# A change to a kernel

A Trainium2 kernel in raw Bass. Each change is traced through the code before it is run; then its result is given, and at the end why.

## The inputs

From the reference program:

~~~python
D_MODEL = 1024
BATCH = 1
SEQ = 2048
DEPTH = 2
CHUNK = 64
N_A_LAYERS = DEPTH // 2
N_B_LAYERS = DEPTH - N_A_LAYERS
RET_HEADS = D_MODEL // 256
RET_QK_DIM = D_MODEL // RET_HEADS
RET_V_DIM = 2 * D_MODEL // RET_HEADS
RET_WIDTH = RET_HEADS * RET_V_DIM
RET_IN = 2 * D_MODEL + 2 * RET_WIDTH
ROPE_BASE = 10000.0
SWA_HEADS = 16
SWA_KV_HEADS = 4
SWA_GROUP = SWA_HEADS // SWA_KV_HEADS
SWA_HEAD_DIM = D_MODEL // SWA_HEADS
SWA_WIDTH = SWA_HEADS * SWA_HEAD_DIM
SWA_IN = 2 * SWA_WIDTH
KV_WIDTH = 2 * SWA_KV_HEADS * SWA_HEAD_DIM
WINDOW = 128
WINDOW_CHUNKS = WINDOW // CHUNK
BAND = WINDOW_CHUNKS * CHUNK
REL_BUCKETS = 32
REL_MAX_DIST = 128
DN_ALPHA = (2 * DEPTH) ** 0.25
DN_BETA = (8 * DEPTH) ** -0.25
LN_EPS = 1e-5
GN_EPS = 1e-5
NEG_INF = -1e30
kernel_name = "yoco_retention_swa_sink_hybrid"
_drawn_inputs = setup_inputs
def setup_inputs(seed: int = 0) -> dict:
    key = jax.random.key(seed)
    ks = jax.random.split(key, 10)
    x = jax.random.normal(ks[0], (BATCH, SEQ, D_MODEL), jnp.float32)
    ret_w_in = jax.random.normal(ks[1], (N_A_LAYERS, D_MODEL, RET_IN), jnp.float32) * D_MODEL ** -0.5
    ret_w_out = jax.random.normal(ks[2], (N_A_LAYERS, RET_WIDTH, D_MODEL), jnp.float32) * (RET_WIDTH ** -0.5 * DN_BETA)
    swa_w_in = jax.random.normal(ks[3], (N_B_LAYERS, D_MODEL, SWA_IN), jnp.float32) * D_MODEL ** -0.5
    swa_w_out = jax.random.normal(ks[4], (N_B_LAYERS, SWA_WIDTH, D_MODEL), jnp.float32) * (SWA_WIDTH ** -0.5 * DN_BETA)
    swa_w_kv = jax.random.normal(ks[5], (D_MODEL, KV_WIDTH), jnp.float32) * D_MODEL ** -0.5
    swa_sinks = jax.random.normal(ks[6], (N_B_LAYERS, SWA_HEADS), jnp.float32) * 0.5
    rel_bias_table = jax.random.normal(ks[7], (REL_BUCKETS, SWA_HEADS), jnp.float32) * 0.5
    ln_gain = 1.0 + 0.02 * jax.random.normal(ks[8], (DEPTH, D_MODEL), jnp.float32)
    ln_bias = 0.02 * jax.random.normal(ks[9], (DEPTH, D_MODEL), jnp.float32)
    return {"x": x, "ret_w_in": ret_w_in, "ret_w_out": ret_w_out, "swa_w_in": swa_w_in,
            "swa_w_out": swa_w_out, "swa_w_kv": swa_w_kv, "swa_sinks": swa_sinks,
            "rel_bias_table": rel_bias_table, "ln_gain": ln_gain, "ln_bias": ln_bias}
def setup_inputs(seed=0):
    import zlib
    import numpy as np
    out = dict(_drawn_inputs(seed))
    spreads = {}
    factors = {'swa_sinks': 35.358, 'rel_bias_table': 4.176}
    for name, (base, spread) in spreads.items():
        noise = np.random.default_rng([zlib.crc32(name.encode()), seed]).standard_normal(out[name].shape)
        drawn = base * np.exp(spread * noise) if base else spread * noise
        out[name] = __import__('jax').numpy.asarray(drawn.astype(out[name].dtype))
    for name, factor in factors.items():
        out[name] = (out[name] * factor).astype(out[name].dtype)
    return out
~~~

## The kernel

This version passes the check below. Parts that the changes do not touch are left out, as marked.

~~~python
from contextlib import ExitStack
import numpy as np
import concourse.bass as bass
from concourse import mybir
ALU = mybir.AluOpType
ACT = mybir.ActivationFunctionType
AX = mybir.AxisListType
F32 = mybir.dt.float32
F32R = mybir.dt.float32r
P = 128
D = 1024
SEQ = 2048
SB = 512
HT = SB // 2
NS = SEQ // SB
NT = SB // P
KD = D // P
RH, RQ, RV = 4, 256, 512
RW = RH * RV
CHUNK = 64
NCH = SB // CHUNK
HEADS, KVH, HD = 16, 4, 64
KVC = KVH * HD
# ... lines 24 to 41 left out
PAIRS = []
# ... lines 43 to 53 left out
VG = 4
RO, KV = 72, 100
Q0, Q1, G0, G1, SO = 104, 108, 112, 116, 120
# ... lines 57 to 72 left out
def prior(s, p, m):
    c = m // 2
    n = FILLS[c].index(p)
    in_turn = PAIRS[FILLS[c][n - 1]][0] != "kv"
    return 2 * (s * len(FILLS[c]) + n) - int(in_turn and m % 2 == 0)
# ... lines 78 to 83 left out
AHEAD, LOAD_AHEAD = 3, 4
# ... lines 85 to 91 left out
def ahead(g, n=AHEAD):
    return REAL[RING[g] + n] if g in RING and RING[g] + n < len(REAL) else NS * NP
def before(g, n):
    return REAL[RING[g] - n] if RING[g] >= n else -1
def plain(s, p):
    return s < PLAIN_BLOCKS and p in PLAIN
def plain_head(H):
    return H % RH == 0 and H // RH < PLAIN_BLOCKS
# ... lines 100 to 103 left out
LOADED, SPLITS = [], []
for _g in range(NS * NP):
    LOADED.append(0 if vacant(_g) else (LOADED[before(_g, LS)] if RING[_g] >= LS else 0) + 16 * loads(_g))
    SPLITS.append((SPLITS[-1] if SPLITS else 0) + (not vacant(_g)))
def n_state(n):
# ... lines 109 to 127 stand in the diff
NU = len(UNITS)
STEPS = NU + 3
# ... lines 130 to 150 left out
def build(nc, a):
    with ExitStack() as ctx:
        base = [(nc.sbuf_base + 31) // 32 * 32]
        def at(name, shape, off, dt=F32):
            return nc.alloc_sbuf_tensor_at(name, shape, dt, offset=off)
        def reserve(nbytes):
            off = base[0]
# ... lines 158 to 162 left out
        KB = 1024
        X = reserve(64 * KB)
# ... lines 165 to 171 left out
        vt = at("vt", [P, NT, KVC], X + 29 * KB)
# ... lines 173 to 175 left out
        R = reserve(32 * KB)
# ... lines 177 to 195 left out
        W = reserve(LS * 4 * KB)
        stage = at("stage", [P, LS, 2, 512], W)
        w_lo = at("w_lo", [P, LS, 2, 512], W, F32R)
        Z = reserve(16 * KB)
        v_raw = at("v_raw", [P, NT, RV], Z)
        v_lo = at("v_lo", [P, NT, RV], Z, F32R)
        v_hi = at("v_hi", [P, NT, RV], Z + 8 * KB, F32R)
        r_out = at("r_out", [P, NT, RV], Z + 8 * KB)
        z = at("z", [P, NT, D], Z)
# ... lines 205 to 211 stand in the diff
        onehot = at("onehot", [BUCKETS, NREL], G + 1 * KB)
        brow = sb("brow", [HEADS, NREL])
        state = sb("state", [P, 2, 2, RV])
        QT, KT = reserve(4 * KB), reserve(4 * KB)
        qrT = at("qrT", [P, 2, SB], QT)
        krT = at("krT", [P, 2, SB], KT)
        sum_hi = [at(f"sum_hi{i}", [P, 4, HT], off, F32R) for i, off in enumerate((QT, KT))]
        KK = reserve(4 * KB)
# ... lines 220 to 245 left out
        accs = ctx.enter_context(nc.psum_tensor("accs", [P, 4, 512], F32))
        acc = [accs[:, m, :] for m in range(4)]
        bank = [None] * 4 + [ctx.enter_context(nc.psum_tensor(f"bank{i}", [P, 512], F32)) for i in range(4, 8)]
        def signal(name):
            return ctx.enter_context(nc.semaphore(name))
        w_loaded = [signal(f"w_loaded{i}") for i in range(LS)]
        w_hi_made, w_split, products = signal("w_hi_made"), signal("w_split"), signal("products")
        x_free, y_free = signal("x_free"), signal("y_free")
        acc_free = [x_free, x_free, y_free, y_free]
        rope_loaded = signal("rope_loaded")
        x_loaded = [signal(f"x_loaded{w}") for w in range(4)]
        res_loaded = [signal(f"res_loaded{t}") for t in range(NT)]
        gb_loaded, kv_moved = signal("gb_loaded"), signal("kv_moved")
        stored = [signal(f"stored{i}") for i in range(2)]
# ... lines 260 to 267 stand in the diff
        sums_stored = [signal(f"sums_stored{i}") for i in range(2)]
        t_made = signal("t_made")
# ... lines 270 to 274 left out
        x1_turned, x1_hi_made, x1_split = signal("x1_turned"), signal("x1_hi_made"), signal("x1_split")
# ... lines 276 to 284 left out
        ln_dve, ln_pool = signal("ln_dve"), signal("ln_pool")
# ... lines 286 to 295 left out
        bias_made, bias_copied, bias_spread = signal("bias_made"), signal("bias_copied"), signal("bias_spread")
# ... lines 297 to 308 left out
        REP = CHUNK * NREL
# ... lines 310 to 313 left out
        def wait_stored(eng, n):
            eng.wait_ge(t_stored[T_BUF[n]], 16 * T_NTH[n])
# ... lines 316 to 337 left out
        def bias_band(j, kvh):
            off = (4 * kvh + 2 * j) * REP + CHUNK - 1
# ... lines 340 to 342 left out
        def x_part(s, u, i):
# ... lines 344 to 386 left out
        def _(sp):
# ... lines 388 to 408 left out
            def store(s, t):
                sp.wait_ge(ln_dve, 8 * s + NT + t + 1)
# ... lines 411 to 440 left out
            for s in range(NS):
                for p in range(NP):
                    load_pair(ahead(s * NP + p, LOAD_AHEAD))
                    to_load = s + 1 if p >= SO else s
                    if 0 < to_load < NS and p in SUM_LOADS:
                        n = SUM_LOADS[p]
                        sp.wait_ge(products, used(to_load * NP - 1 if p < SO else s * NP + (SO + 9 if n == 0 else SO + 7)))
# ... lines 448 to 475 left out
                    if p in (RO + 10, RO + 12):
                        t = 2 + (p - RO - 10) // 2
                        sp.wait_ge(turned, 16 * (s + 1))
                        sp.dma_start(z[:, t, :], x_rows[s * SB + t * P:s * SB + (t + 1) * P, :])\
                            .then_inc(res_loaded[t], 16)
# ... lines 481 to 486 stand in the diff
                        if s == 0:
                            sp.wait_ge(bias_spread, 16)
# ... lines 489 to 491 left out
                                             bias_band(i, kvh)).then_inc(bias_loaded, 16)
# ... lines 493 to 498 stand in the diff
                        for m in range(4):
                            sp.wait_ge(acc_free[m], emptied(s, KV, m))
                        sp.wait_ge(carried, s + 1)
                        lo, hi = slice(0, CHUNK), slice(CHUNK, P)
                        for src, dst, par in ((lo, hi, 0), (hi, lo, 1)):
                            sp.dma_start(kT[dst, par:KVH:2, CHUNK:], kT[src, par:KVH:2, CHUNK:]).then_inc(kv_moved, 16)
                        sp.dma_start(vs[hi, :, :], vt[lo, :, :]).then_inc(kv_moved, 16)
                        sp.dma_start(vs[lo, 1:NT, :], vt[hi, 0:NT - 1, :]).then_inc(kv_moved, 16)
# ... lines 507 to 516 left out
        def _(pe):
            def mm3(dst, lhs, rhs, start, stop, reopened=False):
                mm = nc.tensor.matmul
                mm(dst, lhs[0], rhs[0], start=start, stop=False, skip_group_check=reopened)
                mm(dst, lhs[0], rhs[1], start=False, stop=False, skip_group_check=reopened)
                return mm(dst, lhs[1], rhs[0], start=False, stop=stop, skip_group_check=reopened)
            def weights(g, u, cols=slice(0, 512)):
                return w_hi[:, RING[g] % HS, u, cols], w_lo[:, RING[g] % LS, u, cols]
            def wait_weights(g):
                pe.wait_ge(w_split, SPLITS[g])
            def x1_tile(k, cols):
                return x1_hi[:, k, cols], x1_lo[:, k, cols]
            def plain_pair(s, p, u):
                kind, c, _, i = PAIRS[p]
# ... lines 531 to 625 left out
            def turn_x1(s, t):
# ... lines 627 to 629 left out
                pe.wait_ge(ln_dve, 8 * s + t + 1)
                for g in range(2):
                    u = 2 * t + g
                    if u >= 4:
                        pe.wait_ge(x1_split, 8 * s + u - 3)
                    turn(bank[4 + u % 4], z[:, t, g * 512:(g + 1) * 512], x1_turned)
# ... lines 636 to 663 stand in the diff
                    values(2, k)
                for k in range(KD):
                    if k % 4 == 0:
                        pe.wait_ge(x1_split, 8 * s + 6 + k // 4 + 1)
                    mm = values(3, k)
                mm.then_inc(products, 1)
                for k in range(KD):
                    done = [keys(0, 1, k), keys(1, 1, k)]
                    if k == KD - 1:
# ... lines 673 to 691 left out
            def retain(H, t):
# ... lines 693 to 695 left out
                if t == 0:
                    if plain_head(H):
                        pe.wait_ge(x_free, emptied(H // RH, VG, 1))
# ... lines 699 to 702 left out
                if t == 2:
                    s, h = divmod(H, RH)
                    if plain_head(H):
                        pe.wait_ge(y_free, emptied(s, VG + 2, 3))
# ... lines 707 to 712 left out
                values = (v_hi[:, t, :], v_lo[:, t, :])
# ... lines 714 to 725 left out
            def attend(s, k):
                if k < NU:
                    g, c = UNITS[k]
                    if k == 0:
                        pe.wait_ge(kv_moved, 80 * (s + 1))
                        pe.wait_ge(x1_split, 8 * (s + 1))
                    if c == 0:
                        for m in range(4):
                            pe.wait_ge(acc_free[m], emptied(s, Q1 if g else Q0, m))
# ... lines 735 to 811 left out
        def _(act):
            copy = nc.scalar.activation
            def make_hi(g):
                if g >= NS * NP or vacant(g):
                    return
                act.wait_ge(w_loaded[RING[g] % LS], LOADED[g])
                need(act, products, used(before(g, HS)))
                copy(w_hi[:, RING[g] % HS], stage[:, RING[g] % LS], ACT.Copy).then_inc(w_hi_made, 1)
# ... lines 820 to 823 left out
            def split_x(s, w):
                act.wait_ge(x_loaded[w], 16 * (s + 1))
                if s > 0:
                    act.wait_ge(products, used((s - 1) * NP + SO + (3 if w < 2 else 5)))
                copy(x_pair(w, 0), x_rows_of(s, w), ACT.Copy).then_inc(x_hi, 1)
# ... lines 829 to 838 left out
            def split_ro(s, n):
                q, b = RO_PARTS[n]
                if q == "P1":
                    act.wait_ge(r_copied, 16 * s + 8)
                    act.wait_ge(products, used(s * NP + 3 * HEAD + VG + 1))
                elif q == "P2":
                    act.wait_ge(r_copied, 16 * s + (14 if b else 12))
                    act.wait_ge(products, used(s * NP + 3 * HEAD + VG + 5))
                elif q == "P6":
                    act.wait_ge(r_summed, 8 * s + (S2B if b else S1A))
                    act.wait_ge(products, used(s * NP + 3 * HEAD + VG + 9))
                elif q == "P5":
                    act.wait_ge(r_summed, 8 * s + (S1B if b else S1A))
                    act.wait_ge(products, used(s * NP + 3 * HEAD + VG + 13))
                elif q == "P7":
                    act.wait_ge(r_summed, 8 * s + S3B)
                    act.wait_ge(products, used(s * NP + RO + 3))
                elif q == "P3":
                    act.wait_ge(r_summed, 8 * s + (S4B if b else S4A))
                    act.wait_ge(products, used(s * NP + RO + 7))
                else:
                    act.wait_ge(r_copied, 16 * (s + 1))
                    act.wait_ge(products, used(s * NP + RO + 11))
                copy(ro_dest(n, 0), ro_source(n), ACT.Copy).then_inc(ro_hi, 1)
            def split_so(s, n):
                q = SO_PARTS[n][0]
                hi, _, src = so_view(n)
# ... lines 866 to 868 left out
                elif q == "P2":
                    act.wait_ge(og_dve, 3 * s + n)
                    act.wait_ge(products, used(s * NP + SO - 1))
                elif q in ("P6", "P5", "P7", "P3"):
                    act.wait_ge(o_summed, 4 * s + {"P6": 2, "P5": 3, "P7": 1, "P3": 4}[q])
                    act.wait_ge(products, used(s * NP + SO - 1))
# ... lines 875 to 907 left out
            def square_z(s, t):
                act.wait_ge(z_shifted, NT * s + t + 1)
# ... lines 910 to 916 left out
            def turn_x1_hi(s, t):
                for g in range(2):
                    u = 2 * t + g
                    act.wait_ge(x1_turned, 8 * s + u + 1)
                    if t == 0:
                        act.wait_ge(products, used(s * NP + RO + 23))
                    copy(x1_hi[:, 4 * g:4 * g + 4, t * P:(t + 1) * P],
                         bank[4 + u % 4][:].rearrange("p (e n) -> p e n", e=4), ACT.Copy).then_inc(x1_hi_made, 1)
            for w in range(4):
                split_x(0, w)
                if w < AHEAD:
                    make_hi(w)
            for s in range(NS):
                for p in range(NP):
# ... lines 931 to 937 stand in the diff
                        split_x(s, 2)
                        split_x(s, 3)
# ... lines 940 to 944 left out
                    if h < RH and j < VG:
# ... lines 946 to 956 left out
                        if j == 3:
# ... lines 958 to 961 left out
                            copy(qrT[:], accs[:, 0:2, :], ACT.Copy).then_inc(x_free, 2)
                    if h < RH and j >= VG:
# ... lines 964 to 967 left out
                        if v == 1 and not plain_head(H):
# ... lines 969 to 971 left out
                            act.wait_ge(products, full(s, p, 1))
                            copy(v_raw[:, 0:2, :], accs[:, 0:2, :], ACT.Copy).then_inc(x_free, 2)
# ... lines 974 to 981 stand in the diff
                            if s == 0:
                                act.wait_ge(xs_split, 4)
                            else:
                                act.wait_ge(stored[0], 32 * s)
                                act.wait_ge(stored[1], 32 * s)
                                act.wait_ge(ln_dve, 8 * s)
                            need(act, dstate_full, 8 * H)
                            need(act, turned, 4 * H)
                            act.wait_ge(products, used(s * NP + VG + 2) + 1)
                            copy(v_hi[:, 0:2, :], accs[:, 0:2, :], ACT.Copy).then_inc(v_hi_made, 1)
                            act.wait_ge(products, used(s * NP + VG + 3))
                            copy(v_hi[:, 2:4, :], accs[:, 2:4, :], ACT.Copy).then_inc(v_hi_made, 1)
# ... lines 994 to 1000 left out
                        if plain_head(H):
                            if j - 1 in retain_slots(H)[:2]:
                                t = retain_slots(H).index(j - 1)
                                state_to_hi(H, t + 1)
                                norm_r(H, t)
                            if v == 8:
                                act.wait_ge(bias_copied, 1)
                                need(act, gated, 4 * H)
                                act.wait_ge(products, used(s * NP + VG + 6) + 1)
                                copy(sg[:, 0:2, :], accs[:, 0:2, :], ACT.Silu).then_inc(x_free, 6)
                                act.wait_ge(products, used(s * NP + VG + 7))
                                copy(sg[:, 2:4, :], accs[:, 2:4, :], ACT.Silu).then_inc(y_free, 4)
                        if not plain_head(H) and v == 5:
                            need(act, gated, 4 * H)
                            if h == 0:
                                need(act, ln_dve, 8 * s)
                            state_to_hi(H, 0)
                            if h == 0:
                                make_hi(ahead(g))
                            act.wait_ge(products, full(s, p, 1))
                            copy(sg[:, 0:2, :], accs[:, 0:2, :], ACT.Copy).then_inc(x_free, 2)
# ... lines 1022 to 1024 left out
                        if not plain_head(H) and v == 9:
                            for i in range(2):
                                empty(s, p, i, sg[:, 2 + i, :]).then_inc(acc_free[i], 1)
# ... lines 1028 to 1032 left out
                        if not plain_head(H) and v == 11:
# ... lines 1034 to 1036 left out
                            copy(v_hi[:, 2:4, :], accs[:, 0:2, :], ACT.Copy).then_inc(v_hi_made, 1)
# ... lines 1038 to 1061 left out
                    if p == KV + 2:
                        act.wait_ge(products, full(s, KV + 3, 0))
                        for e in range(2):
                            rows = slice(e * HD, (e + 1) * HD)
                            cp = copy(kT[rows, e, CHUNK:], acc[0][rows, :], ACT.Copy)
                        cp.then_inc(acc_free[0], 1)
                        make_hi(ahead(g))
                        make_hi(ahead(g, AHEAD + 1))
                    if s + 1 < NS and p in NEXT_SUMS[:2]:
                        next_sum_hi(s, NEXT_SUMS.index(p))
# ... lines 1072 to 1078 stand in the diff
                                .then_inc(acc_free[m], 1)
                    if p == Q0 + 3:
                        make_hi(ahead(g))
                    for k in range(STEPS):
# ... lines 1083 to 1096 left out
                        if k == first_step(p):
                            make_hi(ahead(g))
                        if k < NU:
                            act.wait_ge(lowest_ready, NU * s + k + 1)
                            need(act, p_inv, NU * s + k)
                            for i in range(4):
                                scores = pr[:, k % 3, i, 0:BAND + 1]
                                exped = copy(scores, scores, ACT.Exp, bias=lowest[:, i:i + 1], scale=-1.0,
# ... lines 1105 to 1111 stand in the diff
                    if s + 1 < NS and p in NEXT_SUMS[2:]:
                        next_sum_hi(s, NEXT_SUMS.index(p))
                    if p == G1 + 3:
                        for m in range(4):
# ... lines 1116 to 1123 stand in the diff
        @block.vector
        def _(dve):
# ... lines 1126 to 1133 left out
            def make_lo(g):
                if g >= NS * NP or vacant(g):
                    return
                dve.wait_ge(w_hi_made, SPLITS[g])
                nc.vector.tensor_tensor(w_lo[:, RING[g] % LS], stage[:, RING[g] % LS], w_hi[:, RING[g] % HS].bitcast(F32),
                                        sub).then_inc(w_split, 1)
            def split_x(s, w):
                dve.wait_ge(x_hi, 4 * s + w + 1)
                nc.vector.tensor_tensor(x_pair(w, 1), x_rows_of(s, w), x_pair(w, 0).bitcast(F32),
                                        sub).then_inc(x_split, 1)
# ... lines 1144 to 1148 left out
            def first_x_sums():
                tt = nc.vector.tensor_tensor
                tt(s3_tmp[:], x_part(0, 0, 0), x_part(0, 0, 1), sub).then_inc(x_summed, 1)
                dve.wait_ge(x_summed, 1)
                tt(s2_tmp[:], x_part(0, 1, 1), s3_tmp[:], sub).then_inc(x_summed, 1)
                dve.wait_ge(x_summed, 2)
                tt(x_part(0, 0, 0), s2_tmp[:], x_part(0, 0, 0), add).then_inc(x_summed, 1)
                tt(x_part(0, 1, 0), x_part(0, 1, 0), s2_tmp[:], sub).then_inc(x_summed, 1)
# ... lines 1157 to 1175 left out
            def begin_t(n):
                b = t_buf[T_BUF[n]]
                dve.wait_ge(t_loaded[T_BUF[n]], 32 * T_NTH[n])
# ... lines 1179 to 1195 left out
            def rope_k_products(H):
# ... lines 1197 to 1204 left out
                nc.vector.tensor_tensor(krT[:], accs[:, 2:4, :], both(2), ALU.mult).then_inc(y_free, 2)
# ... lines 1206 to 1220 left out
            def ro_sum(s, name):
# ... lines 1222 to 1231 left out
                elif name == "S2A":
                    dve.wait_ge(products, used(s * NP + 3 * HEAD + VG + 9))
# ... lines 1234 to 1239 left out
                elif name == "S1A":
                    dve.wait_ge(products, used(s * NP + 3 * HEAD + VG + 13))
# ... lines 1242 to 1304 left out
            def onto_z(s, p, q, t, c, n=2):
# ... lines 1306 to 1308 left out
                nc.vector.scalar_tensor_tensor(out=zs, in0=zs, scalar=ALPHA, in1=ps, op0=ALU.mult, op1=add,
                                               accum_out=total).then_inc(acc_free[bank_of(q, 0)], n)
            def more_z_sum(s, p, q, before, t, c):
                m = bank_of(before, t % 2)
                dve.wait_ge(products, full(s, p, t % 2))
                dve.wait_ge(acc_free[m], emptied(s, first_pair("so", 0, before), m))
                zs, ps = z_and_acc(q, t, c, 1)
                nc.vector.scalar_tensor_tensor(out=zs, in0=zs, scalar=1.0, in1=ps, op0=ALU.mult, op1=add,
                                               accum_out=zsum[:, t, c:c + 1]).then_inc(acc_free[bank_of(q, 0)], 1)
            def centre(s, t):
                for q in ("P2", "P3") if t < 2 else ("P7", "P4"):
                    m = bank_of(q, t % 2)
                    dve.wait_ge(acc_free[m], emptied(s, first_pair("so", 0, q), m))
# ... lines 1322 to 1324 left out
            def more_z(s, p, q, before, t, c, n=2):
                m = bank_of(before, t % 2 + n - 1)
                dve.wait_ge(products, full(s, p, t % 2 + n - 1))
                dve.wait_ge(acc_free[m], emptied(s, first_pair(PAIRS[p][0], 0, before), m))
                zs, ps = z_and_acc(q, t, c, n)
                nc.vector.tensor_tensor(zs, zs, ps, add).then_inc(acc_free[bank_of(q, 0)], n)
            def half_stats(s, kind, q, t, c):
                m = bank_of(q, t % 2)
                dve.wait_ge(acc_free[m], emptied(s, first_pair(kind, 0, q), m))
# ... lines 1334 to 1389 left out
            def ln_scale(t):
                nc.vector.scalar_tensor_tensor(out=z[:, t, 0:512], in0=z[:, t, 0:512], scalar=rstd[:, t:t + 1],
                                               in1=gb[:, 1, 0:512], op0=ALU.mult, op1=add).then_inc(ln_dve, 1)
# ... lines 1393 to 1395 left out
            def ln_bias(s, w, t):
                dve.wait_ge(dve_chain, chain[0])
                dve.wait_ge(rstd_ready, 24 * s + 16 + NT * w + t + 1)
                nc.vector.scalar_tensor_tensor(out=z[:, t, :], in0=z[:, t, :], scalar=rstd[:, t:t + 1],
                                               in1=gb[:, 1, :], op0=ALU.mult, op1=add).then_inc(ln_dve, 1)
            def add_epsilon(s, t):
                dve.wait_ge(z_squared, NT * s + t + 1)
# ... lines 1403 to 1445 left out
            def turn_x1_lo(s, t):
                for g in range(2):
                    u = 2 * t + g
                    ix = (slice(None), slice(4 * g, 4 * g + 4), slice(t * P, (t + 1) * P))
                    dve.wait_ge(x1_hi_made, 8 * s + u + 1)
                    nc.vector.tensor_tensor(x1_lo[ix], bank[4 + u % 4][:].rearrange("p (e n) -> p e n", e=4),
                                            x1_hi[ix].bitcast(F32), sub).then_inc(x1_split, 1)
# ... lines 1453 to 1481 left out
            nc.vector.tensor_scalar(brow[:], bank[7][0:HEADS, 0:NREL], -1.0, None, ALU.mult).then_inc(bias_copied, 1)
# ... lines 1483 to 1485 left out
            for s in range(NS):
                for p in range(NP):
# ... lines 1488 to 1490 left out
                    last_tail = SO + 11 if s == NS - 1 else NP
                    if h < RH and j == VG:
                        rope_k_products(H)
                    score_first = h < RH and j == score_slot(H) + 1
                    if score_first:
# ... lines 1496 to 1502 stand in the diff
                        split_x(s, 3)
                    if p < NT and s > 0:
                        ln_step(s - 1, p)
                    if h < RH and j < VG:
# ... lines 1507 to 1513 left out
                    if h < RH and j >= VG:
# ... lines 1515 to 1519 left out
                        if v == 2:
                            rope_q_sums()
                            if h == 0:
                                make_lo(ahead(g))
                        if not plain_head(H) and v == 3:
                            dve.wait_ge(products, full(s, p, 1))
# ... lines 1526 to 1531 stand in the diff
                            dve.wait_ge(v_hi_made, 2 * H + 1)
                        if plain_head(H) and v == 4:
                            nc.vector.tensor_tensor(v_lo[:, 0:2, :], accs[:, 0:2, :], v_hi[:, 0:2, :].bitcast(F32),
                                                    sub).then_inc(x_free, 2)
                            dve.wait_ge(v_hi_made, 2 * H + 2)
                            nc.vector.tensor_tensor(v_lo[:, 2:4, :], accs[:, 2:4, :], v_hi[:, 2:4, :].bitcast(F32),
                                                    sub).then_inc(y_free, 2)
                            make_lo(ahead(g))
                        elif v == 4:
# ... lines 1541 to 1544 left out
                        if v == 5 and h == 0 and not plain_head(H):
                            make_lo(ahead(g))
                        if plain_head(H) and j - 1 in retain_slots(H)[:2]:
                            after_retain(H, retain_slots(H).index(j - 1))
                        if not plain_head(H) and v == 8:
                            after_retain(H, 0)
                        if not plain_head(H) and v == 10:
                            dve.wait_ge(x_free, emptied(s, first_pair("vg", h, "P7"), 1))
                            nc.vector.tensor_tensor(sg[:, 2:4, :], sg[:, 2:4, :], accs[:, 2:4, :], add)\
# ... lines 1554 to 1559 stand in the diff
                        if not plain_head(H) and v == 13:
                            dve.wait_ge(products, full(s, p, 1))
                            dve.wait_ge(x_free, emptied(s, first_pair("vg", h, "P6"), 1))
                            nc.vector.tensor_tensor(sg[:, 0:2, :], sg[:, 0:2, :], accs[:, 2:4, :], add)\
                                .then_inc(y_free, 2)
                    if p == RO:
                        after_retain(H - 1, 2)
                    if p == RO + 3:
# ... lines 1568 to 1583 left out
                    if p == KV:
                        turn_x1_lo(s, 1)
                        output_sums(s, "ro", KV - 1)
# ... lines 1587 to 1589 left out
                        if s + 1 < NS:
                            sum_parts(s)
# ... lines 1592 to 1598 stand in the diff
                        for e in range(2):
                            rows = slice(e * HD, (e + 1) * HD)
                            cp = nc.vector.tensor_copy(kT[rows, 2 + e, CHUNK:], acc[1][rows, :])
                        cp.then_inc(acc_free[1], 1)
                        make_lo(ahead(g))
                        make_lo(ahead(g, AHEAD + 1))
                    if s + 1 < NS and p in NEXT_SUMS[:2]:
                        next_sum_lo(s, NEXT_SUMS.index(p))
# ... lines 1607 to 1613 stand in the diff
                            nc.vector.tensor_scalar(qT[:, :, 4 * c + m, :],
                                                    acc[m].rearrange("p (c q) -> p c q", q=CHUNK),
                                                    -HD ** -0.5, None, ALU.mult).then_inc(acc_free[m], 1)
                    if p == Q0 + 3:
                        make_lo(ahead(g))
                    if p == Q1 + 3:
                        dve.wait_ge(kv_moved, 80 * (s + 1))
                        nc.vector.tensor_copy(kcar[:], kT[:, :, SB:SB + CHUNK])
                        nc.vector.tensor_copy(vcar[CHUNK:P, :], vt[CHUNK:P, NT - 1, :]).then_inc(carry_saved, 1)
# ... lines 1623 to 1632 left out
                    if p == G1 + 3:
                        dve.wait_ge(o_copied, NU * (s + 1))
                        for n, (c0, j0, j1) in enumerate(((0, 4, 6), (0, 6, 8), (4, 4, 8))):
                            m = (1, 3, 3)[n]
                            dve.wait_ge(acc_free[m], emptied(s, G1, m))
                            og = qT[:, c0:c0 + 4, j0:j1, :]
                            nc.vector.tensor_tensor(og, og, sgT[:, c0:c0 + 4, j0:j1, :], ALU.mult).then_inc(og_dve, 1)
# ... lines 1640 to 1646 stand in the diff
                        s2v = s2_tmp[:].rearrange("p j (c q) -> p j c q", q=CHUNK)
                        s3v = s3_tmp[:].rearrange("p j (c q) -> p j c q", q=CHUNK)
                        if p == SO:
# ... lines 1650 to 1652 left out
                        elif p == SO + 2:
# ... lines 1654 to 1659 left out
                        nc.vector.tensor_tensor(out_, x, y, op).then_inc(o_summed, 1)
                    if p == last_tail:
# ... lines 1662 to 1669 stand in the diff
                        if (in_block, end) == (s, p):
                            end_t(n)
        @block.gpsimd
        def _(pool):
# ... lines 1674 to 1680 left out
            def load_t(n, in_block, at_slot):
                b = T_BUF[n]
                if 0 < at_slot < RO:
# ... lines 1684 to 1690 stand in the diff
                    pool.dma_start(t_buf[b][:, u], raw_set(n)[:, u]).then_inc(t_loaded[b], 16)
            def store_t(n):
                pool.wait_ge(t_made, T_RANK[n])
                pool.dma_start(t_prep[n], t_buf[T_BUF[n]][:].rearrange("p u j n -> p (u j) n"))\
                    .then_inc(t_stored[T_BUF[n]], 16)
            def load_part(s, n):
# ... lines 1697 to 1701 left out
                pool.wait_ge(products, used((s - 1) * NP + RO + 14 + 3 * n))
# ... lines 1703 to 1705 left out
            def inverse_root(n, i):
# ... lines 1707 to 1712 left out
                else:
                    pool.wait_ge(ln_dve, 8 * s + i + 1)
# ... lines 1715 to 1749 left out
            for s in range(NS):
                for p in range(NP):
# ... lines 1752 to 1755 left out
                    if p == 30 and s == 0:
                        pool.wait_ge(bias_copied, 1)
# ... lines 1758 to 1789 left out
                    if p in (G1, G1 + 1):
                        cs_ = slice(0, 4) if p == G1 else slice(4, 8)
                        pool.wait_ge(o_copied, NU * s + NCH)
                        for m in range(4):
                            pool.wait_ge(acc_free[m], emptied(s, G0, m))
# ... lines 1795 to 1846 left out
~~~

## The check

Each version is built for the chip and then run in the instruction-level simulator with its race detector on. The run must end, and the outputs must be finite and agree with the reference within bounds. A version can fail by a data race, a semaphore race, a deadlock, NaN or inf, wrong values, a read of memory that it has not written, or a refusal by the build. The simulator fills memory that was never written with NaN and refuses most reads of bytes that still belong to an earlier tile.

## Change 1, to the kernel above

~~~diff
--- before.py
+++ after.py
@@ -109,19 +109,23 @@
     return n + 1 - min(n // 4 + 1, RH)
 T_SETS = 28
 RO_SET, SO_SET = 16, 24
-T_PLAN = [(4, 0, 0, -1, 4, 4), (5, 1, 0, -1, 5, 5), (6, 2, 0, 1, 6, 6), (7, 3, 0, 2, 7, 7), (8, 0, 0, 6, 9, 10),
-          (9, 1, 0, 7, 11, 11), (10, 2, 0, 8, 18, 18), (11, 3, 0, 9, 19, 19), (12, 0, 0, 12, 19, 19), (13, 1, 0, 13, 20, 20),
-          (14, 2, 0, 20, 29, 31), (15, 1, 0, 22, 31, 34), (16, 3, 0, 21, 36, 36), (17, 2, 0, 33, 37, 37),
-          (18, 3, 0, 38, 47, 49), (19, 2, 0, 39, 49, 52), (20, 3, 0, 51, 54, 54), (21, 2, 0, 54, 56, 56),
-          (22, 3, 0, 56, 65, 65), (23, 3, 0, 67, 72, 72),
-          (24, 0, 0, 88, 100, 100), (25, 1, 0, 88, 104, 104), (26, 2, 0, 100, 106, 106), (27, 3, 0, 100, 109, 109),
-          (0, 0, 1, 88, 100, 100), (1, 1, 1, 88, 104, 104), (2, 2, 1, 100, 106, 106), (3, 3, 1, 100, 109, 109)]
+T_PLAN = [(4, 0, 0, -1, 4, 4), (5, 1, 0, -1, 5, 5), (6, 2, 0, 1, 8, 8), (7, 3, 0, 2, 10, 10), (8, 0, 0, 7, 11, 11),
+          (9, 1, 0, 8, 18, 18), (10, 2, 0, 10, 19, 19), (11, 4, 0, 9, 20, 20), (12, 3, 0, 18, 21, 21), (13, 1, 0, 21, 31, 31),
+          (14, 2, 0, 22, 34, 34), (15, 4, 0, 23, 36, 36), (16, 3, 0, 25, 37, 37), (17, 2, 0, 37, 39, 39),
+          (18, 4, 0, 38, 49, 49), (19, 3, 0, 39, 52, 52), (20, 2, 0, 43, 54, 54), (21, 4, 0, 53, 56, 56),
+          (22, 3, 0, 55, 57, 57), (23, 4, 0, 60, 70, 70),
+          (24, 0, 0, 88, 100, 100), (25, 2, 0, 100, 104, 104), (26, 3, 0, 100, 106, 106), (27, 4, 0, 103, 109, 109),
+          (0, 0, 1, 88, 100, 100), (1, 2, 1, 100, 104, 104), (2, 3, 1, 100, 106, 106), (3, 4, 1, 103, 109, 109)]
 T_BUF = {n: b for n, b, _, _, _, _ in T_PLAN}
 T_RANK = {n: i + 1 for i, (n, _, _, _, _, _) in enumerate(T_PLAN)}
 T_NTH = {n: [x[1] for x in T_PLAN[:T_RANK[n]]].count(b) for n, b, _, _, _, _ in T_PLAN}
-LATE_SETS = [[n for n, _, in_block, load, _, _ in T_PLAN if in_block == s and load >= 88] for s in range(NS)]
+T_LAST_EARLY = [n for n, buf, _, load, _, _ in T_PLAN if buf == 4 and load < RO][-1]
+def late_sets(s, *bufs):
+    return [n for n, buf, in_block, load, _, _ in T_PLAN if in_block == s and load >= 88 and buf in bufs]
 def score_slot(H):
     return VG + 2 if plain_head(H) else VG + 5
+def late_lo(H):
+    return () if plain_head(H) else (VG + 3, VG + 11)
 def retain_slots(H):
     return (VG + 4, VG + 5, VG + 6) if plain_head(H) else (VG + 7, VG + 10, VG + 13)
 UNITS = [(0, c) for c in range(NCH)] + [(1, c) for c in range(NCH)]
@@ -205,7 +209,7 @@
         xbuf_first = at("xbuf_first", [P, KD, SB], Z)
         G = reserve(8 * KB)
         t_buf = [at(f"t_buf{i}", [P, 2, 2, 512], off)
-                 for i, off in enumerate((R, R + 8 * KB, R + 16 * KB, R + 24 * KB))]
+                 for i, off in enumerate((R, R + 8 * KB, R + 16 * KB, R + 24 * KB, G))]
         sg = at("sg", [P, NT, RV], G)
         gb = at("gb", [P, 2, D], G)
         table = at("table", [BUCKETS, HEADS], G)
@@ -260,8 +264,8 @@
         bias_loaded = signal("bias_loaded")
         state_stored = [signal(f"state_stored{i}") for i in range(2)]
         state_loaded = [signal(f"state_loaded{i}") for i in range(2)]
-        t_loaded = [signal(f"t_loaded{i}") for i in range(4)]
-        t_stored = [signal(f"t_stored{i}") for i in range(4)]
+        t_loaded = [signal(f"t_loaded{i}") for i in range(5)]
+        t_stored = [signal(f"t_stored{i}") for i in range(5)]
         sums_loaded = [signal(f"sums_loaded{i}") for i in range(4)]
         parts_loaded, parts_summed = signal("parts_loaded"), signal("parts_summed")
         sums_hi, sums_split = signal("sums_hi"), signal("sums_split")
@@ -481,6 +485,8 @@
                     if p in (RO + 14, RO + 19):
                         i = (p - RO - 14) // 5
                         sp.wait_ge(gated, 16 * (s + 1))
+                        if s == 0:
+                            wait_stored(sp, T_LAST_EARLY)
                         sp.dma_start(gb[:, i, :], a[("ln_gain", "ln_bias")[i]][0].partition_broadcast(P))\
                             .then_inc(gb_loaded, 16)
                     if p == KV:
@@ -493,6 +499,8 @@
                     if p in (G1, G1 + 2):
                         i = (p - G1) // 2
                         sp.wait_ge(ln_dve, 8 * s + NT)
+                        for n in late_sets(s, 4):
+                            wait_stored(sp, n)
                         sp.dma_start(gb[:, i, :], a[("ln_gain", "ln_bias")[i]][1].partition_broadcast(P))\
                             .then_inc(gb_loaded, 16)
                     if p == KV + 6:
@@ -636,28 +644,45 @@
             def kv_block(s):
                 g0 = s * NP + KV
                 def values(t, k):
-                    return mm3(acc[2 + t // 2][:, (t % 2) * KVC:(t % 2 + 1) * KVC], x1_tile(k, slice(t * P, (t + 1) * P)),
+                    return mm3(acc[2 + t % 2][:, (t // 2) * KVC:(t // 2 + 1) * KVC], x1_tile(k, slice(t * P, (t + 1) * P)),
                                weights(g0 + k // 2, k % 2, slice(KVC, 512)), k == 0, k == KD - 1)
+                def value_part(t, k, x_part, w_part, start, stop):
+                    x = x1_tile(k, slice(t * P, (t + 1) * P))[x_part]
+                    w = weights(g0 + k // 2, k % 2, slice(KVC, 512))[w_part]
+                    nc.tensor.matmul(acc[2 + t][:, 0:KVC], x, w, start=start, stop=stop)
                 def keys(m, i, k):
                     w = weights(g0 + k // 2, k % 2, slice(m * P, (m + 1) * P))
                     return mm3(acc[m][:, i * HT:(i + 1) * HT], w, x1_tile(k, slice(i * HT, (i + 1) * HT)),
                                k == 0, k == KD - 1)
                 turn_x1(s, 1)
-                pe.wait_ge(acc_free[2], prior(s, KV, 2))
+                for m in (2, 3):
+                    pe.wait_ge(acc_free[m], prior(s, KV, m))
+                for t in range(2):
+                    for k in range(KD):
+                        if t == 0 and k % 2 == 0:
+                            pe.wait_ge(w_hi_made, SPLITS[g0 + k // 2])
+                        if k % 4 == 0:
+                            pe.wait_ge(x1_hi_made, 8 * s + 2 * t + k // 4 + 1)
+                        value_part(t, k, 0, 0, k == 0, False)
+                for k in range(KD):
+                    if k % 4 == 0:
+                        pe.wait_ge(x1_split, 8 * s + k // 4 + 1)
+                    value_part(0, k, 1, 0, False, False)
                 for t in range(2):
                     for k in range(KD):
                         if t == 0 and k % 2 == 0:
                             wait_weights(g0 + k // 2)
-                        if k % 4 == 0:
-                            pe.wait_ge(x1_split, 8 * s + 2 * t + k // 4 + 1)
-                        values(t, k)
+                        value_part(t, k, 0, 1, False, t == 0 and k == KD - 1)
+                for k in range(KD):
+                    if k % 4 == 0:
+                        pe.wait_ge(x1_split, 8 * s + 2 + k // 4 + 1)
+                    value_part(1, k, 1, 0, False, k == KD - 1)
                 for m in range(2):
                     pe.wait_ge(acc_free[m], prior(s, KV, m))
                     for k in range(KD):
                         keys(m, 0, k)
                 turn_x1(s, 2)
                 turn_x1(s, 3)
-                pe.wait_ge(acc_free[3], prior(s, KV, 3))
                 for k in range(KD):
                     if k % 4 == 0:
                         pe.wait_ge(x1_split, 8 * s + 4 + k // 4 + 1)
@@ -931,7 +956,7 @@
                     g = s * NP + p
                     h, j = divmod(p, HEAD)
                     H = RH * s + h
-                    hi_behind = h < RH - 1 and j == VG + 9 or p in (VG + 3, VG + 4 if plain(s, p) else VG + 5, RO + 8, KV - 1, KV + 2, KV + 3, Q0 + 3)
+                    hi_behind = h < RH and (j == VG + 3 or h < RH - 1 and j == VG + 9) or p in (SO + 10, SO + 12, VG + 4 if plain(s, p) else VG + 5, RO + 8, KV - 1, KV + 2, KV + 3, Q0 + 3)
                     if first_step(p) is None and not hi_behind:
                         make_hi(ahead(g))
                     if p == 0 and s > 0:
@@ -974,8 +999,7 @@
                         if v == 3:
                             act.wait_ge(q_roped, H + 1)
                             copy(qr_hi[:], qrT[:], ACT.Copy).then_inc(q_hi_made, 1)
-                            if h == 0:
-                                make_hi(ahead(g))
+                            make_hi(ahead(g))
                         if v == 2 and plain_head(H):
                             state_to_hi(H, 0)
                         if v == 4 and plain_head(H):
@@ -1072,7 +1096,7 @@
                     if p in (Q0 + 3, Q1 + 3):
                         c = int(p == Q1 + 3)
                         if c == 0:
-                            for n in LATE_SETS[s][:2]:
+                            for n in late_sets(s, 0, 1):
                                 wait_stored(act, n)
                         for m in (0, 1):
                             empty(s, p - 3, m, qT[:, :, 4 * c + m, :], scale=-HD ** -0.5, last=p)\
@@ -1105,7 +1129,7 @@
                                              accum_out=rsum[:, i:i + 1])
                             exped.then_inc(p_exped, 1)
                         if p == G0 + 3 and step_place(k)[1] == 0:
-                            for n in LATE_SETS[s][2:]:
+                            for n in late_sets(s, 2, 3):
                                 wait_stored(act, n)
                             for m in range(4):
                                 empty(s, G0, m, sgT[:, :, m, :], ACT.Silu, last=p).then_inc(acc_free[m], 1)
@@ -1116,8 +1140,10 @@
                             empty(s, G1, m, sgT[:, :, 4 + m, :], ACT.Silu, last=p).then_inc(acc_free[m], 1)
                     for n in SO_SPLITS.get(p, ()):
                         split_so(s, n)
-                    if p in (SO + 10, SO + 12) and s + 1 < NS:
-                        split_x(s + 1, (p - SO - 10) // 2)
+                    if p in (SO + 10, SO + 12):
+                        if s + 1 < NS:
+                            split_x(s + 1, (p - SO - 10) // 2)
+                        make_hi(ahead(g))
                     if p == NP - 1 and s == NS - 1:
                         for t in range(NT - 1):
                             norm_last_z(t)
@@ -1496,7 +1522,7 @@
                         evacuate_score(H, 0)
                         make_lo(ahead(g))
                     if first_step(p) is None and p not in (VG + 2, VG + 4 if plain(s, p) else VG + 5, RO + 8, RO + 24, KV - 2, KV - 1, KV + 2, KV + 3, Q0 + 3)\
-                            and not score_first and p < SO:
+                            and not (score_first or h < RH and j in late_lo(H)) and p < SO:
                         make_lo(ahead(g))
                     if p == 0 and s > 0:
                         split_x(s, 2)
@@ -1526,6 +1552,7 @@
                             dve.wait_ge(x_free, emptied(s, first_pair("vg", h, "P1"), 1))
                             nc.vector.tensor_tensor(v_raw[:, 0:2, :], v_raw[:, 0:2, :], accs[:, 2:4, :], add)\
                                 .then_inc(y_free, 2)
+                            make_lo(ahead(g))
                         if v == 4:
                             dve.wait_ge(q_hi_made, H + 1)
                             nc.vector.tensor_tensor(qr_lo[:], qrT[:], qr_hi[:].bitcast(F32), sub).then_inc(q_split, 1)
@@ -1554,6 +1581,7 @@
                                 .then_inc(y_free, 2)
                         if not plain_head(H) and v == 11:
                             after_retain(H, 1)
+                            make_lo(ahead(g))
                             dve.wait_ge(v_hi_made, 2 * H + 2)
                             nc.vector.tensor_tensor(v_lo[:, 2:4, :], accs[:, 0:2, :], v_hi[:, 2:4, :].bitcast(F32),
                                                     sub).then_inc(x_free, 2)
@@ -1592,7 +1620,8 @@
                     if p == KV + 1:
                         nc.vector.tensor_copy(kT[:, :, 0:CHUNK], kcar[:]).then_inc(carried, 1)
                         dve.wait_ge(products, full(s, KV, 0))
-                        nc.vector.tensor_copy(vt[:].rearrange("p (m t) n -> p m (t n)", m=2), accs[:, 2:4, :])\
+                        nc.vector.tensor_copy(vt[:].rearrange("p (t m) n -> p m t n", m=2),
+                                              accs[:, 2:4, :].rearrange("p m (t n) -> p m t n", t=2))\
                             .then_inc(y_free, 2)
                     if p == KV + 2:
                         dve.wait_ge(products, full(s, KV + 3, 1))
@@ -1607,7 +1636,7 @@
                     if p in (Q0 + 3, Q1 + 3):
                         c = int(p == Q1 + 3)
                         if c == 0:
-                            for n in LATE_SETS[s][:2]:
+                            for n in late_sets(s, 0, 1):
                                 wait_stored(dve, n)
                         for m in (2, 3):
                             dve.wait_ge(products, full(s, p, m))
@@ -1640,7 +1669,8 @@
                     if SO <= p:
                         if p < last_tail:
                             output_sums(s, "so", p)
-                        make_lo(ahead(g))
+                        if p not in (SO + 10, SO + 12):
+                            make_lo(ahead(g))
                     for n in SO_SPLITS.get(p, ()):
                         split_so(s, n)
                     if p in (SO, SO + 2, SO + 5):
@@ -1662,8 +1692,10 @@
                         for t in (2, 3):
                             half_stats(s, "so", "P7", t, 1)
                         last_norm(s)
-                    if p in (SO + 10, SO + 12) and s + 1 < NS:
-                        split_x(s + 1, (p - SO - 10) // 2)
+                    if p in (SO + 10, SO + 12):
+                        if s + 1 < NS:
+                            split_x(s + 1, (p - SO - 10) // 2)
+                        make_lo(ahead(g))
                     for n, _, in_block, _, begin, end in T_PLAN:
                         if (in_block, begin) == (s, p):
                             begin_t(n)
@@ -1684,7 +1716,9 @@
                     pool.wait_ge(products, used(at_slot - 1))
                 if T_NTH[n] > 1:
                     pool.wait_ge(t_stored[b], 16 * (T_NTH[n] - 1))
-                if at_slot > RO:
+                if b == 4 and at_slot > RO:
+                    pool.wait_ge(ln_dve, 8 * in_block + NT)
+                elif at_slot > RO:
                     pool.wait_ge(r_summed, 8 * (in_block + 1))
                     pool.wait_ge(ro_split, 14 * in_block + (10 if b < 2 else 14))
                 for u in range(2):
~~~

### Trace

1. The diff in order.
 - `T_PLAN` is re-timed and gains buffer 4. `T_LAST_EARLY`, `late_sets` and `late_lo` are new.
 - `t_buf` gains a fifth tensor at offset `G`. `t_loaded` and `t_stored` grow to 5.
 - SP's two `gb` loads gain waits on `t_stored[4]`.
 - `kv_block` puts the values of tiles 0 and 1 in banks 2 and 3, in hi/lo passes, and waits for bank 3 earlier.
 - ACT: `make_hi` moves at v == 3 for every head and at SO+10 and SO+12. The late waits become `late_sets(s, 0, 1)` and `late_sets(s, 2, 3)`.
 - DVE: `make_lo` moves at v == 3, v == 11, SO+10 and SO+12. The `vt` copy is re-indexed.
 - Pool: `load_t` for buffer 4 after RO waits on `ln_dve`.

2. Value banks. `values(t, k)` writes bank 2 + t % 2, columns (t // 2)*256 onward: t=0 is bank 2 at 0, t=1 bank 3 at 0, t=2 bank 2 at 256, t=3 bank 3 at 256. The copy views `vt` as "(t m)", so tile index = 2t' + m, with m the bank and t' the column half. Tile 2 is m=0, t'=1, which matches. Both views are [P, 2, 2, 256].

3. Do the start flags destroy a partial sum? Tile 0 opens bank 2 with start at k=0 and tile 1 opens bank 3. The Trainium skill's PSUM page says that a starting matmul clears the bits of its whole bank. Tile 1's start is in another bank, so tile 0 keeps its bits. Tile 2 starts in bank 2 only after tile 0 has its last pass (x hi, w lo, k=7). Clearing bits leaves finished data alone. Each of tiles 0 and 1 gets hi·hi, lo·hi and hi·lo over eight k. The stop flags fall on tile 0's hi·lo and tile 1's lo·hi, which are last for each.

4. Waits of the new order. Hi·hi for t=0 waits `w_hi_made` at `SPLITS[g0 + k // 2]` and `x1_hi_made` at 8s+1, then 8s+2; t=1 waits 8s+3 and 8s+4. The lo pass waits `x1_split` 8s+1, 8s+2, and for t=1 8s+3, 8s+4. These counts agree with ACT's `8 * s + u + 1` numbering. Banks 2 and 3 are waited with `prior(s, KV, m)` before the first write, so the removed later wait on bank 3 is covered.

5. Size of the fifth buffer. [P, 2, 2, 512] fp32 is 2*2*512*4 = 8192 bytes per partition, and `G = reserve(8 * KB)`. It fits exactly and adds no space. It covers all of G, though, so every other name there needs checking: `sg` [P, 4, 512] = 8192 bytes, `gb` [P, 2, 1024] = 8192 bytes, and `table` with `onehot`.

6. Against `gb`. Early sets: SP waits `wait_stored(sp, T_LAST_EARLY)` at RO+14 in block 0. The last early buffer-4 set is 23. Buffer 4's sets in order are 11, 15, 18, 21, 23, 27, 3, so `T_NTH[23]` = 5 and the wait is `t_stored[4]` >= 80. Late sets: set 27 loads at slot 103 after `ln_dve` >= 8*0 + 4, and the `gb` load at G1 = 112 waits `t_stored[4]` >= 96. Set 3 in block 1 loads after `ln_dve` >= 12, and the load at G1 waits >= 112. The `gb` side is closed by those lines.

7. Against `sg`: who keeps it apart from `t_buf[4]` before RO? HEAD = 18 because RO = 72 covers four heads, and v = j - VG is consistent with `retain_slots` ending at VG+13 = 17. In block 0, head 0 is the plain one if `PLAIN_BLOCKS` is at least 1. Then v == 8 at p = 12 gives `copy(sg[:, 0:2, :], accs[:, 0:2, :], ACT.Silu)` and the same for 2:4. Set 11 is (11, 4, 0, 9, 20, 20): loaded at 9, read and summed by DVE at slot 20. The DMA's waits are `products, used(8)` and, with `T_NTH` = 1, no `t_stored`. Its completion increments `t_loaded[4]`.

8. Does ACT wait for that DMA or for its store? The printed waits ahead of the `sg` write at v == 8 are `bias_copied` 1, `gated` 0, and `products` at VG+6 and VG+7. None names `t_loaded[4]` or `t_stored[4]`. DVE takes set 11 only at slot 20 in `begin_t`, with `dve.wait_ge(t_loaded[T_BUF[n]], 32 * T_NTH[n])`. So the DMA write of G after slot 8's products and ACT's Silu write of G after slot 10's have no edge between them. Even with the DMA finished early, set 11 is overwritten before DVE reads it.

9. A middle trip, for a head that is not plain whatever `PLAIN_BLOCKS` is. Set 15 is (15, 4, 0, 23, 36, 36). Head 1 writes `sg[:, 0:2, :]` at v == 5, p = 18 + 4 + 5 = 27, after `need(act, gated, 4 * H)` and `products`. DVE also does `sg[:, 2:4, :] + accs` at v == 10, p = 32, and `sg[:, 0:2, :]` at v == 13, p = 35. Set 15 should lie in those bytes from 23 to 36. `gated` counts the previous head's gating and says nothing of the DMA.

10. Last trip. Set 23 is (23, 4, 0, 60, 70, 70). Head 3 writes `sg` at p = 54 + 9 = 63 and accumulates until 71, while the set waits in G for slot 70. DVE's `begin_t(23)` at 70 would work on `sg` bytes in place. Set 18 (38 to 49) has the same clash with head 2's write at 45. Could the old buffers have met this? They were all in R, apart from `sg`, so the collision is new.

11. Other moves. `make_hi` at v == 3 is excluded from the general call by `j == VG + 3`, and at SO+10 and SO+12 by the same set, so each pair is made once. DVE's `late_lo` slots VG+3 and VG+11 each have a new call. A plain head gives `()`, and head 0's existing exclusions stay. No lost call shows, although some definitions around them are left out. `late_sets(s, 0, 1)` gives set 24 in block 0, for `qT`'s writers; `late_sets(s, 2, 3)` gives 25 and 26. Where `qT` and `sgT` sit in R is left out.

12. Weighing. The `kv_block` rewrite and the `gb` guards hold on the printed lines. The fifth buffer shares all 8 KiB of G with `sg`, which is live in every head, and only `gb` got waits. The clash is met in block 0, near slots 9 to 12 or at the latest near slot 27, before any later point where a hang could matter. Overwritten weight sums would also give wrong values later, but the unordered DMA write against ACT's `sg` write comes first. The forecast is a data race.

Verdict before the run: it fails with a data race (chance of passing: 7 in 100).

### Result

The version failed with a data race.

~~~text
RaceCondition: Single-core race (core 0)
WRITE(sg_95) without proper synchronization with prior op WRITE(t_buf4_94) that updates t_loaded4 to 16, but this WRITE only waited on t_loaded4 >= 0. The prior op is SDMA packets on SWDGE queue 0 (qPoolDynamic) engines 0,1,2,3,4,5,6,7,8,9,10,11,12,13,14,15 (#17 on engine 0).
Prior Instruction I-23922 :  PL DMACopy wait:S[products]>=26 out=[dt.float32@t_buf4_94_set:[[2048, 128], [512, 2], [1, 512]]] in=[dt.float32@ret_w_in_set+2362368:[[6144, 128], [2048, 2], [1, 512]]] queue=qPoolDynamic mode=Copy oob_is_err=True cce_op=AluOpType.bypass single_packet=False ant_dge_precooked=False  update:S[t_loaded4]+=16
Current Instruction I-14843 : ACT Activation out=[dt.float32@sg_95_set:[[2048, 128], [1, 1024]]] in=[dt.float32@accs_set:[[2048, 128], [1, 1024]], 0, 1, 0] func=ActivationFunctionType.Silu  update:S[x_free]+=6
~~~

## Trying a fix

Steps 5, 7 and 8 found it: set 11 in `t_buf4`, fetched after `products` 26, against ACT's `sg` Silu with `t_loaded4` at 0. Steps 9 and 10 repeat it. Early sets need R's four buffers; G can serve late sets 27 and 3, where `gb` is already guarded.

~~~diff
--- before.py
+++ after.py
@@ -110,9 +110,9 @@
 T_SETS = 28
 RO_SET, SO_SET = 16, 24
-T_PLAN = [(4, 0, 0, -1, 4, 4), (5, 1, 0, -1, 5, 5), (6, 2, 0, 1, 8, 8), (7, 3, 0, 2, 10, 10), (8, 0, 0, 7, 11, 11),
-          (9, 1, 0, 8, 18, 18), (10, 2, 0, 10, 19, 19), (11, 4, 0, 9, 20, 20), (12, 3, 0, 18, 21, 21), (13, 1, 0, 21, 31, 31),
-          (14, 2, 0, 22, 34, 34), (15, 4, 0, 23, 36, 36), (16, 3, 0, 25, 37, 37), (17, 2, 0, 37, 39, 39),
-          (18, 4, 0, 38, 49, 49), (19, 3, 0, 39, 52, 52), (20, 2, 0, 43, 54, 54), (21, 4, 0, 53, 56, 56),
-          (22, 3, 0, 55, 57, 57), (23, 4, 0, 60, 70, 70),
+T_PLAN = [(4, 0, 0, -1, 4, 4), (5, 1, 0, -1, 5, 5), (6, 2, 0, 1, 6, 6), (7, 3, 0, 2, 7, 7), (8, 0, 0, 6, 9, 10),
+          (9, 1, 0, 7, 11, 11), (10, 2, 0, 8, 18, 18), (11, 3, 0, 9, 19, 19), (12, 0, 0, 12, 19, 19), (13, 1, 0, 13, 20, 20),
+          (14, 2, 0, 20, 29, 31), (15, 1, 0, 22, 31, 34), (16, 3, 0, 21, 36, 36), (17, 2, 0, 33, 37, 37),
+          (18, 3, 0, 38, 47, 49), (19, 2, 0, 39, 49, 52), (20, 3, 0, 51, 54, 54), (21, 2, 0, 54, 56, 56),
+          (22, 3, 0, 56, 65, 65), (23, 3, 0, 67, 72, 72),
           (24, 0, 0, 88, 100, 100), (25, 2, 0, 100, 104, 104), (26, 3, 0, 100, 106, 106), (27, 4, 0, 103, 109, 109),
           (0, 0, 1, 88, 100, 100), (1, 2, 1, 100, 104, 104), (2, 3, 1, 100, 106, 106), (3, 4, 1, 103, 109, 109)]
@@ -120,5 +120,4 @@
 T_RANK = {n: i + 1 for i, (n, _, _, _, _, _) in enumerate(T_PLAN)}
 T_NTH = {n: [x[1] for x in T_PLAN[:T_RANK[n]]].count(b) for n, b, _, _, _, _ in T_PLAN}
-T_LAST_EARLY = [n for n, buf, _, load, _, _ in T_PLAN if buf == 4 and load < RO][-1]
 def late_sets(s, *bufs):
     return [n for n, buf, in_block, load, _, _ in T_PLAN if in_block == s and load >= 88 and buf in bufs]
@@ -486,6 +485,4 @@
                         i = (p - RO - 14) // 5
                         sp.wait_ge(gated, 16 * (s + 1))
-                        if s == 0:
-                            wait_stored(sp, T_LAST_EARLY)
                         sp.dma_start(gb[:, i, :], a[("ln_gain", "ln_bias")[i]][0].partition_broadcast(P))\
                             .then_inc(gb_loaded, 16)
~~~

Early sets regain the buffers and slots that passed, so no set lies in G while `sg` is live. Buffer 4 then holds only sets 27 and 3; SP's `gb` loads at G1 wait for 16 and 32 on `t_stored[4]`. The `T_LAST_EARLY` wait has nothing left to guard. The risks are the moved weight splits beside the older early slots, and faults in the late plan or `kv_block` that the race hid. Chance of passing: 77 in 100.

The patched version passed the check.

The run confirms that keeping early sets out of `G` clears the race and that sets 27 and 3 can use it in the simulator; the patched version was not run on a chip. The patch cures the fault but gives up buffer 4 and the re-timing for early sets. "Early sets need R's four buffers" is too strong: a set stored before slot 12 could use `G`, if ACT's first `sg` write waits for that store and the load for the bias reads.

## Why change 1 failed

Where one is made by a DMA and the other by a compute engine, shared bytes need an edge from the earlier tensor's last use to the next tensor's first write. Waits on `bias_copied`, `gated` and `products` order other work and say nothing of set 11's Pool DMA. Before the change, all four set buffers lay in R, so `sg` needed no such edge.

A chip would be harmed (not run). DMA and ACT run independently, and whichever write lands last wins. Even if the DMA lands first, Silu data replaces set 11 before slot 20.

The trace in hindsight. Steps 7 and 8 decided it, and they hold. The message also settles step 7's doubt whether block 0's first head is plain, since the Silu with `x_free` += 6 stands only in the plain head's branch. HEAD = 18 in that step was inferred, because the line is left out. Step 5 listed `table` and `onehot` as sharers of `G`, but no later step checked them. The patched version loads no set into `G` before slot 103. The further clashes of steps 9 and 10 (sets 15, 18 and 23 against heads 1 to 3) were never reached by a run; the patched version removes them, since its buffer 4 holds only late sets.

To carry over. When a change adds a buffer at an address other tensors already use, list every tensor at that address and lay each one's live slots beside the new buffer's load-to-store span. A wait added for one sharer (`gb`) does not by itself protect another (`sg`).
